# A change to a kernel

A Trainium2 kernel in Tile. Each change is traced through the code before it is run; then its result is given, and at the end why.

## The inputs

From the reference program:

~~~python
D_MODEL = 1024
BATCH = 1
SEQ = 1024
DEPTH = 1
GRID_W = 64
CTX_LEN = 256
HEAD_DIM = 64
A_HEADS = 8
A_KV_HEADS = 2
A_GROUPS = A_HEADS // A_KV_HEADS
B_HEADS = 8
B_KV_HEADS = 2
B_GROUPS = B_HEADS // B_KV_HEADS
WINDOW = 128
BLOCK = 128
ROPE_THETA = 10000.0
D_FF = 2816
CONV_WIDTH = 3
LN_EPS = 1e-5
QK_EPS = 1e-6
N_MOD = 6
DEEPNORM_ALPHA = (2.0 * DEPTH) ** 0.25
DEEPNORM_BETA = (8.0 * DEPTH) ** -0.25
OFF_QA = 0
OFF_KA = OFF_QA + A_HEADS * HEAD_DIM
OFF_VA = OFF_KA + A_KV_HEADS * HEAD_DIM
OFF_QB = OFF_VA + A_KV_HEADS * HEAD_DIM
OFF_KB = OFF_QB + B_HEADS * HEAD_DIM
OFF_VB = OFF_KB + B_KV_HEADS * HEAD_DIM
OFF_GA = OFF_VB + B_KV_HEADS * HEAD_DIM
OFF_GB = OFF_GA + D_MODEL
IN_COLS = OFF_GB + D_MODEL
kernel_name = "hybrid_window_axial_gqa_convffn_dit_layer"
_drawn_inputs = setup_inputs
def setup_inputs(seed: int = 0) -> dict:
    key = jax.random.key(seed)
    ks = jax.random.split(key, 24)
    f32 = jnp.float32
    def normal(k, shape, scale):
        return jax.random.normal(k, shape, f32) * scale
    L = DEPTH
    return {
        "x": normal(ks[0], (BATCH, SEQ, D_MODEL), 1.0),
        "c": normal(ks[1], (BATCH, D_MODEL), 1.0),
        "ctx": normal(ks[2], (BATCH, CTX_LEN, D_MODEL), 1.0),
        "c_ctx": normal(ks[3], (D_MODEL,), 1.0),
        "w_mod": normal(ks[4], (L, D_MODEL, N_MOD * D_MODEL), 0.5 * D_MODEL ** -0.5),
        "b_mod": normal(ks[5], (L, N_MOD * D_MODEL), 0.02),
        "w_in": normal(ks[6], (L, D_MODEL, IN_COLS), D_MODEL ** -0.5),
        "b_in": normal(ks[7], (L, IN_COLS), 0.02),
        "attn_sink": normal(ks[8], (L, A_HEADS), 0.5),
        "q_norm_g": 1.0 + normal(ks[9], (L, HEAD_DIM), 0.05),
        "k_norm_g": 1.0 + normal(ks[10], (L, HEAD_DIM), 0.05),
        "w_branch_a": normal(ks[11], (L, A_HEADS * HEAD_DIM, D_MODEL), (A_HEADS * HEAD_DIM) ** -0.5),
        "w_branch_b": normal(ks[12], (L, B_HEADS * HEAD_DIM, D_MODEL), (B_HEADS * HEAD_DIM) ** -0.5),
        "w_out": normal(ks[13], (L, D_MODEL, D_MODEL), DEEPNORM_BETA * D_MODEL ** -0.5),
        "ln1_g": 1.0 + normal(ks[14], (L, D_MODEL), 0.05),
        "ln1_b": normal(ks[15], (L, D_MODEL), 0.02),
        "w_up": normal(ks[16], (L, D_MODEL, 2 * D_FF), D_MODEL ** -0.5),
        "conv_w": normal(ks[17], (L, CONV_WIDTH, 2 * D_FF), CONV_WIDTH ** -0.5),
        "conv_b": normal(ks[18], (L, 2 * D_FF), 0.02),
        "w_down": normal(ks[19], (L, D_FF, D_MODEL), DEEPNORM_BETA * D_FF ** -0.5),
        "ln2_g": 1.0 + normal(ks[20], (L, D_MODEL), 0.05),
        "ln2_b": normal(ks[21], (L, D_MODEL), 0.02),
    }
def setup_inputs(seed=0):
    import zlib
    import numpy as np
    out = dict(_drawn_inputs(seed))
    spreads = {}
    factors = {'ctx': 8.0,
     'c_ctx': 4.175,
     'b_mod': 6.204,
     'b_in': 8.0,
     'attn_sink': 8.0,
     'q_norm_g': 8.0,
     'k_norm_g': 8.0,
     'w_branch_a': 3.036,
     'ln1_b': 2.857,
     'conv_b': 8.0,
     'ln2_b': 2.756}
    for name, (base, spread) in spreads.items():
        noise = np.random.default_rng([zlib.crc32(name.encode()), seed]).standard_normal(out[name].shape)
        drawn = base * np.exp(spread * noise) if base else spread * noise
        out[name] = jnp.asarray(drawn.astype(out[name].dtype))
    for name, factor in factors.items():
        out[name] = (out[name] * factor).astype(out[name].dtype)
    return out
~~~

## The kernel

This version passes the check below. Parts that the changes do not touch are left out, as marked.

~~~python
from contextlib import ExitStack
import concourse.bass as bass
import concourse.tile as tile
from concourse import mybir
from concourse._compat import with_exitstack
F32 = mybir.dt.float32
R32 = mybir.dt.float32r
AF = mybir.ActivationFunctionType
ALU = mybir.AluOpType
AX = mybir.AxisListType
P = 128
D = 1024
# ... lines 13 to 15 left out
NT = 8
HD = 64
# ... lines 18 to 24 left out
HALF = 512
# ... lines 26 to 39 left out
LN2_S = slice(0, 512), slice(512, 768), slice(768, 1024)
# ... lines 41 to 58 left out
LN1_S = slice(0, 512), slice(512, 768), slice(768, 1024)
# ... lines 60 to 70 left out
):
    nc = tc.nc
    PSUM = bass.MemoryType.PSUM
    def split(src, hi, lo, hi_eng, lo_eng):
        if hi_eng is nc.scalar:
            nc.scalar.copy(hi, src)
        elif hi_eng is nc.gpsimd:
            nc.gpsimd.tensor_scalar(out=hi, in0=src, scalar1=1.0, scalar2=0.0, op0=ALU.mult, op1=ALU.add)
        else:
            hi_eng.tensor_copy(hi, src)
        lo_eng.tensor_tensor(out=lo, in0=src, in1=hi.bitcast(F32), op=ALU.subtract)
# ... lines 82 to 89 left out
    identr = ctile([P, P], R32, "identr")
# ... lines 91 to 123 left out
    qp = tc.alloc_tile_pool(name="qp", bufs=1, side="right", reuse_waits="tile")
    maskr = qp.tile([P, 2, P], R32, tag="mask", name="maskr")
# ... lines 126 to 129 left out
    ropet = ht("ropet", (P, 2, NT, HD))
    ropec, ropes = ropet[:, 0], ropet[:, 1]
    gcol = ph1.tile([P, 2, HD], F32, tag="gcol", name="gcol")
# ... lines 133 to 136 left out
    def wsplit(wr, nm, le="vector"):
        wh = ph1.tile([P, 512], R32, tag="wp", name=f"wh{nm}", bufs=8)
        wl = ph1.tile([P, 512], R32, tag="wp", name=f"wl{nm}", bufs=8)
        split(wr, wh, wl, nc.scalar, getattr(nc, le))
# ... lines 141 to 148 left out
    def spread_load(src, n, engs):
        rows[n] = ht(f"row{n}")
        hput(f"row{n}")
        for m, eng in enumerate(engs):
# ... lines 153 to 189 left out
    def modulate(k):
        last = k + 1 == KT
        if k:
            if not last:
                w0.append([ph1.tile([P, 512], R32, tag="wp", name=f"w{a}qb{k + 1}", bufs=8) for a in "hl"])
# ... lines 195 to 197 left out
        hh = hTp.tile([P, T], R32, tag="hT", name=f"hh{k}", bufs=16)
        hl = hTp.tile([P, T], R32, tag="hT", name=f"hl{k}", bufs=16)
# ... lines 200 to 206 left out
        if k == 0:
            product(1, 0)
            w = [ph1.tile([P, 512], R32, tag="wp", name=f"w{a}qb0", bufs=8) for a in "hl"]
            split(wr1[0], *w, nc.vector, nc.gpsimd)
            w0.append(w)
            high(slice(0, HALF))
            high(slice(HALF, T))
            product(0, 1)
            low(slice(0, HALF))
            product(1, 1)
            low(slice(HALF, T))
            w0.append(wsplit(wr1[1], "qb1"))
        else:
            high(slice(0, T))
# ... lines 221 to 223 left out
            low(slice(0, T))
# ... lines 225 to 236 left out
    acc = [acc_tile(f"q1acc{t}") for t in range(NT)]
# ... lines 238 to 243 left out
    for k in range(KT):
# ... lines 245 to 254 left out
        for a in (0, 4):
            ts = [slice(t * P, (t + 1) * P) for t in range(a, a + 4)]
            if k == KT - 1:
                for t, s in enumerate(ts):
                    mm3(acc[a + t], (h[0][:, s], h[1][:, s]), w, False, True)
                continue
            for t, s in enumerate(ts):
                nc.tensor.matmul(acc[a + t], h[0][:, s], w[0], start=k == 0, stop=False)
                nc.tensor.matmul(acc[a + t], h[0][:, s], w[1], start=False, stop=False)
            for t, s in enumerate(ts):
# ... lines 265 to 281 left out
    def bc(ap, H):
        return ap.unsqueeze(1).to_broadcast([P, H, HD])
    def rope(eng, dst, src, H, cs, sn, nm, t1=None, t2=None):
        if t1 is None:
            t1, t2 = pw(f"rt1{nm}"), pw(f"rt2{nm}")
        eng.tensor_tensor(out=t1.rearrange("p (h d) -> p h d", d=HD), in0=src.rearrange("p (h d) -> p h d", d=HD),
                          in1=bc(cs, H), op=ALU.mult)
# ... lines 289 to 302 left out
    def rms_square(x3, sq):
        nc.scalar.activation(sq.rearrange("p (h d) -> p h d", d=HD), x3, AF.Square)
    def rms_scale(x3, H, nm, sq, ss=None, late=False):
        if not late:
            rms_square(x3, sq)
        if ss is None:
            ss = ph1.tile([P, 8], F32, tag="ss", name=f"ss{nm}", bufs=4)[:, 0:H]
        nc.vector.tensor_reduce(out=ss, in_=sq.rearrange("p (h d) -> p h d", d=HD), axis=AX.X, op=ALU.add)
        nc.vector.tensor_scalar(out=ss, in0=ss, scalar1=1.0 / HD, scalar2=QK_EPS, op0=ALU.mult, op1=ALU.add)
        if not late:
            rms_power(ss, H)
        return ss
    def rms_power(ss, H):
        nc.gpsimd.tensor_tensor(out=ss, in0=ss, in1=mhalf[:, 0:H], op=ALU.pow)
    def rms_apply(x3, H, ss):
        nc.vector.tensor_tensor(out=x3, in0=x3, in1=ss.unsqueeze(2).to_broadcast([P, H, HD]), op=ALU.mult)
    def q_evac(br, t, acc, bias):
        if t % 2 == 0:
            Q[br, t] = ht(f"Q{br}_{t}", (P, 2, 512))
        qq = Q[br, t - t % 2]
        q = qq[:, t % 2]
        if br == 0:
            nc.vector.scalar_tensor_tensor(out=q, in0=acc, scalar=0.125, in1=bias, op0=ALU.mult, op1=ALU.add)
        else:
            nc.vector.tensor_tensor(out=q, in0=acc, in1=bias, op=ALU.add)
    def qtile(br, t):
        return Q[br, t - t % 2][:, t % 2]
    def qpost(br, t):
        q = qtile(br, t)
        q3 = q.rearrange("p (h d) -> p h d", d=HD)
        if br == 0:
            def r0():
                rope(nc.gpsimd if t % 3 == 2 else nc.vector, q, q, 8, ropec[:, t], ropes[:, t], f"q0_{t}")
            return [r0]
        st = {}
        def s1():
            st["tb"] = ph1.tile([P, 2, HD], F32, tag="tb", name=f"tbq{t}", bufs=4)
            gfold(st["tb"], 0, t, nc.gpsimd)
            rms_square(q3, sqq[0][:, t % 2])
        def s1b():
            rms_scale(q3, 8, f"q{t}", sqq[0][:, t % 2], pqs[:, t], True)
            if t == NT - 1:
                sqq.clear()
                hput("sqq")
        def s1c():
            rms_power(pqs[:, t], 8)
            nc.gpsimd.tensor_scalar(out=nqs[:, t], in0=pqs[:, t], scalar1=-1.0, scalar2=0.0, op0=ALU.mult, op1=ALU.add)
        def s2():
            tb = st["tb"]
            rope(nc.gpsimd if t % 3 == 2 else nc.vector, q, q, 8, tb[:, 0], tb[:, 1], f"q1_{t}")
        return [s1, s1b, s1c, s2]
    sqq = [ht("sqq", (P, 2, 512))]
    for t in range(NT):
        q_evac(1, t, acc[t], bias_qb)
    KL, KC, VT = [], [], []
    def kv_alloc():
        KL.extend(ht(f"KL{h}", dt=R32) for h in range(4))
        KC.append(ht("KC", (P, 4, NC), R32))
        VT.extend(ht(f"VT{t}", (P, 2, 4, P), R32) for t in range(5))
    def kv_post(t, kv):
        st = {}
        kb = kv[:, 128:256].rearrange("p (h d) -> p h d", d=HD)
        def s1():
            vt = VT[t // 2][:, t % 2]
            v3 = kv[:, 256:512].rearrange("p (h d) -> p h d", d=HD)
            nc.scalar.copy(vt[:, :, 0:HD], v3)
            tp = pw(f"ktp{t}")
            st["tp"] = tp = [tp[:, n * P:(n + 1) * P] for n in range(4)]
            st["ss"] = rms_scale(kb, 2, f"k{t}", tp[3])
            if t < NT:
                st["tb"] = ph1.tile([P, 2, HD], F32, tag="tb", name=f"tbk{t}", bufs=4)
                gfold(st["tb"], 1, t, nc.vector)
                rope(nc.vector, kv[:, 0:128], kv[:, 0:128], 2, ropec[:, t], ropes[:, t], f"ka{t}", tp[0], tp[1])
            nc.gpsimd.tensor_tensor(out=vt[:, :, HD:P], in0=v3, in1=vt[:, :, 0:HD].bitcast(F32), op=ALU.subtract)
        def s2():
            rms_apply(kb, 2, st["ss"])
            tp = st["tp"]
            if t < NT:
                tb = st["tb"]
                rope(nc.vector, kv[:, 128:256], kv[:, 128:256], 2, tb[:, 0], tb[:, 1], f"kb{t}", tp[2], tp[3])
            else:
                nc.gpsimd.tensor_tensor(out=kb, in0=kb, in1=bc(gcol[:, 1], 2), op=ALU.mult)
            st["ks"] = ks = pw(f"ks{t}", (P, 4, P), R32)
            k3 = kv[:, 0:256].rearrange("p (h d) -> p h d", d=HD)
            split(k3, ks[:, :, 0:HD], ks[:, :, HD:P], nc.vector, nc.vector)
        def s3():
            ks = st["ks"]
            tr = acc_tile(f"ktr{t}", R32).rearrange("p (h q) -> p h q", h=4)
            for h in range(4):
                nc.tensor.transpose(tr[:, h], ks[:, h], identr)
            if t < NT:
                for h in range(4):
                    (nc.vector.tensor_copy if t == NT - 1 else nc.scalar.copy)(KL[h][:, t * P:(t + 1) * P], tr[:, h])
            else:
                nc.scalar.copy(KC[0][:, :, (t - NT) * P:(t - NT + 1) * P], tr)
        return [s1] + [lambda: None] * GAP + [s2, s3]
    data = mybir.DependencyInfo(mybir.DependencyClass.Sync, mybir.DependencyReason.DATA)
    class Unit:
        def __init__(self, br, i, g):
            self.br, self.i, self.g = br, i, g
            self.id = f"{br}_{i}_{g}"
            if br == 1:
                self.k0, self.w, self.nc_ = 0, T, 2
                self.kt = list(range(10))
            else:
                w = [j for j in (i - 1, i, i + 1) if 0 <= j < NT]
                self.k0, self.w, self.nc_ = w[0] * P, len(w) * P, 1
                self.kt = w + [8, 9]
            self.n = br * 2 * NT + i * 2 + g
        def qprep(self, mk=None):
            nm = self.id
            q3 = qtile(self.br, self.i)[:, self.g * 256:(self.g + 1) * 256].rearrange("p (h d) -> p h d", d=HD)
            qs = qp.tile([P, 4, P], R32, tag="qs", name=f"qs{nm}", bufs=1)
            split(q3, qs[:, :, 0:HD], qs[:, :, HD:P], nc.gpsimd, nc.gpsimd)
            tr = (mk or pt_tile)(f"qtr{nm}", R32)
            for h in range(4):
                nc.tensor.transpose(tr[:, h * P:(h + 1) * P], qs[:, h], identr)
            q1 = qp.tile([P, 512], R32, tag="q1", name=f"q1{nm}", bufs=2)
            q2 = qp.tile([P, 512], R32, tag="q2", name=f"q2{nm}", bufs=2)
            nc.scalar.copy(q1, tr)
            nc.sync.dma_start(q2[0:HD].bitcast(F32), q1[HD:P].bitcast(F32))
            nc.sync.dma_start(q2[HD:P].bitcast(F32), q1[0:HD].bitcast(F32))
            self.q = q1, q2
        def qk(self, o, h, ks, stop=True):
            hs = slice(h * P, (h + 1) * P)
            nc.tensor.matmul(o, self.q[0][:, hs], ks, start=True, stop=False)
            nc.tensor.matmul(o, self.q[1][:, hs], ks, start=False, stop=stop)
        def begin(self):
            self.nm = small(f"nm_{self.id}", (P, 4))
            self.sm = small(f"sm_{self.id}", (P, 4))
            self.other = negsink[:, self.g * 4:self.g * 4 + 4]
        def qscale(self, t):
            return t[:, self.i, self.g * 4:self.g * 4 + 4]
        def lat(self, h):
            kh = self.br * 2 + self.g
            s = None if self.w == 256 and h in S1 else s_tile(f"s{self.id}_{h}")
            if s is None:
                s = pt_tile(f"s{self.id}_{h}")
                self.qk(s[:, 0:256], h, KL[kh][:, self.k0:self.k0 + 256], False)
                if self.i == 0:
                    nc.tensor.matmul(s[:, 128:256], identr, maskr[:, 1], start=False, stop=True)
                else:
                    nc.tensor.matmul(s[:, 0:128], identr, maskr[:, 0], start=False, stop=True)
                self.qk(s[:, 256:512], h, KC[0][:, kh])
                o = s
            elif self.br == 1:
                for c in (0, 512):
                    self.qk(s[:, c:c + 512], h, KL[kh][:, c:c + 512])
                o = s
            else:
                w = self.w
                l = s[:, 512 - w:512]
                self.qk(l, h, KL[kh][:, self.k0:self.k0 + w], False)
                if w == 384:
                    nc.tensor.matmul(l.rearrange("p (a b) -> p a b", b=P)[:, 0::2, :], identr, maskr,
                                     start=False, stop=True)
                elif self.i == 0:
                    nc.tensor.matmul(l[:, 128:256], identr, maskr[:, 1], start=False, stop=True)
                else:
                    nc.tensor.matmul(l[:, 0:128], identr, maskr[:, 0], start=False, stop=True)
                self.qk(s[:, 512:512 + NC], h, KC[0][:, kh])
                o = s[:, 512 - w:512 + NC]
            hs = slice(h, h + 1)
            if self.br:
                row, out = self.p[:, h, 0:NK], self.p[:, h, 0:T]
            else:
                n = self.w + NC
                if h == 0:
                    nc.gpsimd.tensor_scalar(out=self.p[:, :, n], in0=sinkb[:, self.g * 4:self.g * 4 + 4], scalar1=-1.0,
                                            scalar2=0.0, op0=ALU.mult, op1=ALU.add)
                row, out = (self.p[:, h, 0:m] for m in (n + 1, n))
            nc.vector.tensor_scalar(out=out, in0=o, scalar1=self.qscale(nqs)[:, hs] if self.br else -1.0,
                                    scalar2=self.other[:, hs], op0=ALU.mult, op1=ALU.min, accum_out=self.nm[:, hs])
            nc.scalar.activation(row, row, AF.Exp, bias=self.nm[:, hs], scale=-1.0, accum_out=self.sm[:, hs])
            if h == 3:
                self.bits = p_tile(self, f"pb{self.id}", R32)
                self.owner = nc.scalar.copy(self.bits[:, 3, NK + 1:NK + 2], onec).ins.name
        def cxp(self, h0):
            kh = self.br * 2 + self.g
            s = pt_tile(f"sx{self.id}_{h0}")
            for n, h in enumerate((h0, h0 + 1)):
                self.qk(s[:, n * NC:(n + 1) * NC], h, KC[0][:, kh])
            for n, h in enumerate((h0, h0 + 1)):
                hs = slice(h, h + 1)
                nc.vector.tensor_scalar(out=self.p[:, h, T:NK], in0=s[:, n * NC:(n + 1) * NC], scalar1=self.qscale(nqs)[:, hs],
                                        scalar2=FBIG, op0=ALU.mult, op1=ALU.min, accum_out=self.other[:, hs])
        def norm(self):
            nc.vector.reciprocal(self.sm, self.sm)
        def rows(self):
            tr = pt_tile(f"str{self.id}")
            nc.tensor.transpose(tr[0:4, 0:P], self.sm, ident)
            self.rb = att.tile([P, 2, P], F32, tag="rb", name=f"rb{self.id}", bufs=2)
            row = self.rb[0:4, 0]
            if self.br:
                nc.vector.reciprocal(row, tr[0:4, 0:P])
            else:
                nc.scalar.copy(row, tr[0:4, 0:P])
            dn = dpool.tile([4, P], F32, tag=f"dn{self.id}", name=f"dn{self.id}")
            tokens.append(f"dn{self.id}")
            nc.sync.dma_start(dn, row)
            for a in range(2):
                nc.sync.dma_start(self.rb[a * HD:(a + 1) * HD],
                                  dn.rearrange("(b a) q -> a b q", a=2)[a].partition_broadcast(HD))
        def score_steps(self):
            steps = [lambda h=h: self.lat(h) for h in range(4)]
            if not self.br:
                return steps + [self.norm]
            steps.insert(2, lambda: self.cxp(2))
            return steps
        def context(self):
            self.begin()
            self.p = p_tile(self, f"p{self.id}")
            if self.br:
                self.other = small(f"nmc_{self.id}", (P, 4))
                self.cxp(0)
        def value_steps(self):
            nm, kt = self.id, self.kt
            vh = self.br * 2 + self.g
            last = self.id == f"1_{NT - 1}_1"
            parts = {}
            def tr_step(n):
                tr = pt_tile(f"ptr{nm}_{n}", R32)
                for h in range(4):
                    i = nc.tensor.transpose(tr[:, h * P:(h + 1) * P], self.bits[:, h, n * P:(n + 1) * P], identr)
                    tc.add_manual_dep(i.ins, self.owner, data, reason="the row's words are read under another type")
                tr = tr.bitcast(F32)
                hi = att.tile([P, 512], R32, tag="pth", name=f"pth{nm}_{n}", bufs=4)
                lo = att.tile([P, 512], R32, tag="ptl", name=f"ptl{nm}_{n}", bufs=4)
                pooled = n in POOL_LO[self.br] and not last and (self.br or 2 <= 2 * self.i + self.g < 2 * NT - 3)
                if pooled:
                    rw = side_tile()
                    nc.scalar.copy(rw, tr)
                    split(rw, hi, lo, nc.gpsimd, nc.gpsimd)
# ... lines 536 to 549 left out
            def out_step():
                av = self.av
                up = att.tile([HD, 512], F32, tag="up", name=f"up{nm}", bufs=1)
                ot = att.tile([P, 2, P], F32, tag="ot", name=f"ot{nm}", bufs=1)
                if last:
                    low = av
                    nc.scalar.copy(up, av[HD:P])
                else:
                    low = side_tile()
                    nc.scalar.copy(low, av)
                    nc.gpsimd.tensor_scalar(out=up, in0=low[HD:P], scalar1=1.0, scalar2=0.0, op0=ALU.mult, op1=ALU.add)
                oe = nc.gpsimd if (self.br or self.i >= NT - 2) and not last else nc.vector
                for h in range(2):
                    oe.tensor_tensor(out=ot[h * HD:(h + 1) * HD],
                                     in0=low[0:HD].rearrange("p (a b q) -> p a b q", b=2, q=P)[:, :, h],
# ... lines 565 to 567 left out
                qs = slice((self.i % 4) * P, (self.i % 4 + 1) * P)
                split(ot, otile(self.br, hf, 0, self.g)[:, :, qs], otile(self.br, hf, 1, self.g)[:, :, qs],
# ... lines 570 to 603 left out
    units = [Unit(br, i, g) for br in (0, 1) for i in range(NT) for g in range(2)]
# ... lines 605 to 608 left out
    def fetch_raw():
        while raws[0] < len(rawq) and raws[0] - raws[1] < RAWB:
# ... lines 611 to 620 left out
            if NT in tiles:
# ... lines 622 to 624 left out
    def prefetch(gi, k):
# ... lines 626 to 634 left out
        nm, src, tiles = groups[gi]
# ... lines 636 to 640 left out
        if cx is not None:
            nc.scalar.activation(cx, cx, AF.Identity, bias=modx[:, k:k + 1], scale=modx[:, 8 + k:9 + k])
            c = [ph1.tile([P, NC], R32, tag="ch", name=f"c{a}{k}", bufs=4) for a in "hl"]
            split(cx, *c, nc.vector, nc.vector)
# ... lines 645 to 670 left out
    def gate(f, hf):
        ps = acc_tile(f"g{f}_{hf}")
        s = slice(hf * HALF, (hf + 1) * HALF)
        for k in range(KT):
            h, l = ready["g", f][k // 4]
            n = slice(k % 4 * P, (k % 4 + 1) * P)
# ... lines 677 to 687 left out
    queue = [qpost(1, t) for t in range(NT)]
# ... lines 689 to 717 left out
    for n, (gi, k) in enumerate(order):
# ... lines 719 to 737 left out
        nm, src, tiles = groups[gi]
# ... lines 739 to 742 left out
        for t in tiles:
            if t < NT:
                s = slice(t * P, (t + 1) * P)
                a = hT[k][0][:, s], hT[k][1][:, s]
            else:
                s = slice((t - NT) * P, (t - NT + 1) * P)
# ... lines 749 to 751 left out
        if k == KT - 1:
            for t in sorted(tiles, key=lambda t: (t < NT, t)):
# ... lines 754 to 775 left out
    def otile(br, hf, hl, g):
        key = br, hf, hl, g
        if key not in O:
            O[key] = opool.tile([P, 2, HALF], R32, tag="O", name="O%d%d%d%d" % key, bufs=12)
# ... lines 780 to 795 left out
    def small(name, shape):
        return att.tile(list(shape), F32, tag=name.split("_")[0], name=name,
# ... lines 798 to 812 left out
    def branch_steps(br, wsrc, halves, wpool, engs, f2s=range(4)):
        steps = []
        w = {}
        def ld(f, key):
            r = wpool.tile([P, 4, P], F32, tag="wraw", name=f"rwb{br}_{key}", bufs=2)
            nc.sync.dma_start(r, wsrc[f // 2][:, (f % 2) * 4:(f % 2) * 4 + 4])
            if br and f % 2:
                both = ht(f"wf{f}", (P, 2, 512), R32)
                h, l = (both[:, a].rearrange("p (a b) -> p a b", b=P) for a in (0, 1))
            else:
                h, l = (wpool.tile([P, 4, P], R32, tag=f"w{a}", name=f"{a}wb{br}_{key}", bufs=1) for a in "hl")
            split(r, h, l, *engs)
# ... lines 825 to 838 left out
        for n, f in enumerate(fs):
# ... lines 840 to 845 left out
    def done(br, i, g):
        if g and i % 2:
            hput(f"Q{br}_{i - 1}")
        if g and i == NT - 1:
            hput(f"KL{br * 2}", f"KL{br * 2 + 1}")
# ... lines 851 to 853 left out
    for u in range(nu + 1):
# ... lines 855 to 865 left out
        for hf, (u0, u1) in enumerate(FILL):
# ... lines 867 to 874 left out
        for lst, of, sp in ((ss, 0.0, SPAN[u >= 17]), (vs, VOFF, VSPAN), (fs, 0.0, 1.0)):
            for n, st_ in enumerate(lst):
# ... lines 877 to 891 left out
    def weight(src, nm, n=8, tag="w", he=None, le=None, rtag="raw"):
# ... lines 893 to 898 left out
        if tag is None:
            h, l = (ht(f"{a}{nm}", (P, n, P), R32) for a in "hl")
        else:
            pool = wq if tag == "w" else post
            h, l = (pool.tile([P, 8, P], R32, tag=tag, name=f"{a}{nm}", bufs=4)[:, 0:n] for a in "hl")
        split(r, h, l, he or nc.gpsimd, le or nc.gpsimd)
# ... lines 905 to 913 left out
    qp.release()
# ... lines 915 to 925 left out
    def hsl(hf):
        return slice(hf * HALF, (hf + 1) * HALF)
# ... lines 928 to 947 left out
    def merge(f, parts=(slice(0, T),)):
        m = bT[0, f]
        mh, ml = ht(f"mh{f}", dt=R32), ht(f"ml{f}", dt=R32)
        for s in parts:
            nc.vector.tensor_tensor(out=m[:, s], in0=m[:, s], in1=bT[1, f][:, s], op=ALU.add)
            split(m[:, s], mh[:, s], ml[:, s], nc.scalar, nc.vector)
# ... lines 954 to 958 left out
    for f in range(2, KT):
# ... lines 960 to 963 left out
        for hs in halves:
# ... lines 965 to 967 left out
            for j in range(4):
                k = (f % 2) * 4 + j
                for m, hf in enumerate(hs):
# ... lines 971 to 973 left out
        merge(f, [slice(hs[0] * HALF, (hs[-1] + 1) * HALF) for hs in halves])
# ... lines 975 to 1022 left out
    def ln_steps(zs, zq, s, nm, emit, first, gap, gap1, gap2, each, pm=2, order=range(KT)):
# ... lines 1024 to 1027 left out
        def stat_mm(t):
# ... lines 1029 to 1032 left out
            ts = slice(s.start + t * P, s.start + (t + 1) * P)
# ... lines 1034 to 1050 left out
        def cast():
            both = sml(f"bc{nm}") if 2 * w <= HALF else None
            for i, a in enumerate("rm"):
# ... lines 1054 to 1068 left out
        return lead + [(HALF / 0.8 if lead else first, stats), (gap, diags), (gap1, cast)] + [(gap2 if n == 0 else each, lambda f=f: apply(f))
                                                for n, f in enumerate(order)]
# ... lines 1071 to 1083 left out
    def emit1(f, s):
        hf = s.start // HALF
        w = s.stop - s.start
        c = slice(s.start - hf * HALF, s.stop - hf * HALF)
        if c.start == 0:
            tp["B", f, hf] = ht(f"B{f}_{hf}", (P, 2, HALF), R32)
# ... lines 1090 to 1111 left out
    def build(k):
        (b11, b21), (b12, b22) = [[z[:, a] for a in (0, 1)] for z in (zt_[k, 0], tp["v", k])]
        st = {}
        def parts(a, e):
            for p in "hl":
                tp[a + p, k] = ht(f"T{a}{p}_{k}", (P, 2, HALF), R32)
# ... lines 1118 to 1141 left out
    def ring(name, shape, dt=R32, which=None):
# ... lines 1143 to 1145 left out
    def wring(src, nm, n=8, le=None, which=None):
# ... lines 1147 to 1149 left out
        split(r, h, l, nc.scalar, le or (nc.gpsimd if npair[0] % 4 else nc.vector))
# ... lines 1151 to 1186 left out
    def dsrc(p, k):
        w = w_dn[k], w_dn[NH + k]
        lo, hi = slice(0, 4), slice(4, 8)
# ... lines 1190 to 1193 left out
    def dload(p, k, mk):
# ... lines 1195 to 1197 left out
        pool, tag, bufs = (post, "raw", 3) if n < 3 else (*xs[n - 3], 1)
# ... lines 1199 to 1204 left out
        h, l = (mk(f"{a}d{p}_{k}", (P, 2, HALF), R32) for a in "hl")
        split(r, h, l, nc.scalar, nc.vector)
# ... lines 1207 to 1243 left out
    def up_mm(j, gv, slices):
        ps, w, done = up_start(j, gv)
        for s in slices:
# ... lines 1247 to 1250 left out
            c = slice(s.start - hf * HALF, s.stop - hf * HALF)
# ... lines 1252 to 1256 left out
    def conv_in(j, gv):
        if gv == 0:
            hslot[f"c0_{j}"] = pool, tag = cs[j % 2]
# ... lines 1260 to 1279 left out
    for si, s in enumerate(LN1_S):
# ... lines 1281 to 1285 left out
    cs = [hfree.pop(0) for _ in range(2)]
# ... lines 1287 to 1340 left out
    def pairs(j, *names):
        for n in names:
# ... lines 1343 to 1346 left out
            t = wtile[j, n] = pool.tile([P, 2, HALF], R32, tag=tag, name=f"w{n}_{j}", bufs=4)
            split(wsrc.pop((j, n)), t[:, 0], t[:, 1], nc.scalar, getattr(nc, UE[list(prods).index(n)]))
    def prod(j, n, o, start, stop):
        w = wtile.pop((j, n))
        for k in range(4):
            c = slice(k * P, (k + 1) * P)
# ... lines 1353 to 1356 left out
    lohalf, hihalf = slice(0, HALF), slice(HALF, T)
    def up_tile(j):
# ... lines 1359 to 1362 left out
        pool, tag = cs[j % 2]
# ... lines 1364 to 1399 left out
    hfree += cs
# ... lines 1401 to 1427 left out
    d3, evict, after = [], [], []
    h0, h1 = hsl(0), hsl(1)
    def product(p):
        tags = sides[nside[0] % 2]
        nside[0] += 1
        acc = [ps4.tile([P, HALF], F32, tag=f"r{n}", name=f"p{p}_{f}") for f, n in enumerate(tags)]
        for k in range(NH):
# ... lines 1435 to 1443 left out
            for f in range(4):
                c = slice(f * P, (f + 1) * P)
# ... lines 1446 to 1524 left out
    def tok(f):
# ... lines 1526 to 1528 left out
        for t in range(nt):
            ts = slice(t * P, (t + 1) * P)
            nc.tensor.matmul(st[:, t:t + 1], z[:, ts], onec, start=False, stop=True, skip_group_check=True)
        for t in range(nt):
            ts = slice(t * P, (t + 1) * P)
# ... lines 1534 to 1538 left out
        for t in range(nt):
            ts = slice(t * P, (t + 1) * P)
            nc.tensor.matmul(st[:, nt + t:nt + t + 1], pr[2 + f // 4][:, f % 4, ts], onec, start=False, stop=True,
                             skip_group_check=True)
    def last_mm(o, f, r, ks):
        q = slice(r.start - HALF, r.stop - HALF)
        c = slice(f * P, (f + 1) * P)
        for k in ks:
# ... lines 1547 to 1550 left out
    yl = [pst(n, f"yl{f}")[:, 0:w] for f, n in enumerate(yb)]
# ... lines 1552 to 1563 left out
    for f, done_ in enumerate(((7,), (0,), (1,), (2, 3))):
# ... lines 1565 to 1586 left out
    for t, a in OTO:
# ... lines 1588 to 1594 left out
        ts = slice(s.start + t * P, s.start + (t + 1) * P)
# ... lines 1596 to 1605 left out
def _arrange(i):
    import numpy as np
    def A(a):
        return np.ascontiguousarray(a)
    x = np.asarray(i["x"])[0]
    ctx = np.asarray(i["ctx"])[0]
    w_mod = np.asarray(i["w_mod"])[0]
    w_in = np.asarray(i["w_in"])[0]
    b_in = np.asarray(i["b_in"])[0]
    w_up = np.asarray(i["w_up"])[0]
    w_dn = np.asarray(i["w_down"])[0]
    qa = np.arange(0, 512)
    qb = np.arange(768, 1280)
    kv = np.concatenate([np.arange(512, 640), np.arange(1280, 1408), np.arange(640, 768), np.arange(1408, 1536)])
    def col(v):
        return np.asarray(v).reshape(-1, P).T
    def tiles(w):
        k, n = w.shape
        return w.reshape(k // P, P, n // P, P).transpose(2, 1, 0, 3)
    def pair(w):
        t = tiles(w)
        return t.reshape(4, 2, P, 4, P).transpose(0, 2, 1, 3, 4).reshape(4, P, 8, P)
    up = tiles(w_up)
    up = np.stack([up[:NF], up[NF:]], 1).reshape(2 * NF, P, 8, P)
    dn = w_dn.reshape(NF, P, 8, P)
    cw = np.asarray(i["conv_w"])[0]
    pos = np.arange(T)
    inv = (np.float32(10000.0) ** (-np.arange(16, dtype=np.float32) / np.float32(16))).astype(np.float32)
    ar = (pos // GRID).astype(np.float32)[:, None] * inv
    ac = (pos % GRID).astype(np.float32)[:, None] * inv
    cs = np.concatenate([np.cos(ar), np.cos(ar), np.cos(ac), np.cos(ac)], 1).astype(np.float32)
    sn = np.concatenate([-np.sin(ar), np.sin(ar), -np.sin(ac), np.sin(ac)], 1).astype(np.float32)
    qi = np.arange(P)[:, None]
    ki = np.arange(P)[None, :]
    big = np.float32(-(2.0 ** 100))
    mask = np.concatenate([np.where(ki >= qi, np.float32(0), big), np.where(ki <= qi, np.float32(0), big)], 1)
    a = dict(
        xT=A(x.T).reshape(KT, P, T),
        ctxT=A(ctx.T).reshape(KT, P, NC),
        c_row=A(np.asarray(i["c"])[0]),
        cc_row=A(np.asarray(i["c_ctx"])),
        wmodT=A(w_mod.T).reshape(48, P, D),
        bmod=A(col(np.asarray(i["b_mod"])[0])),
        w_kv=A(w_in[:, kv]).reshape(KT, P, 512),
        w_qa=A(w_in[:, qa]).reshape(KT, P, 512),
        w_qb=A(w_in[:, qb]).reshape(KT, P, 512),
        w_g=A(tiles(w_in[:, 1536:])),
        b_kv=A(b_in[kv]),
        b_qa=A(b_in[qa]),
        b_qb=A(b_in[qb]),
        b_g=A(col(b_in[1536:])),
        sink=A(np.asarray(i["attn_sink"])[0]),
        qg=A(np.asarray(i["q_norm_g"])[0]),
        kg=A(np.asarray(i["k_norm_g"])[0]),
        w_a=A(pair(np.asarray(i["w_branch_a"])[0])),
        w_b=A(pair(np.asarray(i["w_branch_b"])[0])),
        w_out=A(tiles(np.asarray(i["w_out"])[0])),
        ln1=A(np.concatenate([col(np.asarray(i["ln1_g"])[0]), col(np.asarray(i["ln1_b"])[0])], 1)),
        ln2=A(np.concatenate([col(np.asarray(i["ln2_g"])[0]), col(np.asarray(i["ln2_b"])[0])], 1)),
        ln2_row=A(np.stack([np.asarray(i["ln2_g"])[0], np.asarray(i["ln2_b"])[0]])).reshape(2, 2, HALF),
        w_up=A(up),
        conv=A(cw.reshape(3, 2 * NF, P).transpose(2, 1, 0)),
        convb=A(col(np.asarray(i["conv_b"])[0])),
        w_dn=A(dn),
        rope_c=A(cs.reshape(NT, P, HD).transpose(1, 0, 2)),
        rope_s=A(sn.reshape(NT, P, HD).transpose(1, 0, 2)),
        ident_in=np.eye(P, dtype=np.float32),
        mask_in=A(mask),
    )
    return a
def _assemble(got):
    import numpy as np
    got = np.asarray(got)
    s = LN2_S[-1].start
    r = np.empty((T, KT, P), got.dtype)
    r[:s] = got[:, :, :s].transpose(2, 0, 1)
    r[s:] = got[:, :, s:].reshape(KT, P, -1, P).transpose(2, 1, 0, 3).reshape(T - s, KT, P)
    return r.reshape(1, T, D)
def kernel(**inputs):
    import concourse.bacc as _bacc
    import concourse.tile as _tile
    from concourse import mybir as _mybir
    from concourse.bass_utils import run_bass_kernel_spmd as _run
    nc = _bacc.Bacc("TRN2", target_bir_lowering=False, num_devices=1)
    arrays, args = {}, {}
    for name, a in _arrange(inputs).items():
        arrays[f"in_{name}_dram"] = a
        args[name] = nc.dram_tensor(f"in_{name}_dram", a.shape, _mybir.dt.from_np(a.dtype), kind="ExternalInput").ap()
    out = nc.dram_tensor("out_0_dram", (KT, P, T), _mybir.dt.float32, kind="ExternalOutput").ap()
    with _tile.TileContext(nc) as tc:
        layer_kernel(tc, out=out, **args)
    r = _run(nc, [arrays], core_ids=[0])
    return _assemble(r.results[0]["out_0_dram"])
~~~

## The check

Each version is built for the chip and then run in the instruction-level simulator with its race detector on. The run must end, and the outputs must be finite and agree with the reference within bounds. A version can fail by a data race, a semaphore race, a deadlock, NaN or inf, wrong values, a read of memory that it has not written, or a refusal by the build. The simulator fills memory that was never written with NaN and refuses most reads of bytes that still belong to an earlier tile. Tile gives a tile its slot at its first write; tiles of one tag take their slots in the order in which the code first writes them, while other ready work may be reordered; a deadlock over slots is found when the kernel is built.

## Change 1, to the kernel above

~~~diff
--- before.py
+++ after.py
@@ -384,7 +384,11 @@
                 nc.gpsimd.tensor_tensor(out=kb, in0=kb, in1=bc(gcol[:, 1], 2), op=ALU.mult)
             st["ks"] = ks = pw(f"ks{t}", (P, 4, P), R32)
             k3 = kv[:, 0:256].rearrange("p (h d) -> p h d", d=HD)
-            split(k3, ks[:, :, 0:HD], ks[:, :, HD:P], nc.vector, nc.vector)
+            if 4 <= t < NT:
+                split(k3[:, 0:2], ks[:, 0:2, 0:HD], ks[:, 0:2, HD:P], nc.vector, nc.vector)
+                split(k3[:, 2:4], ks[:, 2:4, HD:P], ks[:, 2:4, 0:HD], nc.vector, nc.vector)
+            else:
+                split(k3, ks[:, :, 0:HD], ks[:, :, HD:P], nc.vector, nc.vector)
         def s3():
             ks = st["ks"]
             tr = acc_tile(f"ktr{t}", R32).rearrange("p (h q) -> p h q", h=4)
@@ -427,6 +431,11 @@
             hs = slice(h * P, (h + 1) * P)
             nc.tensor.matmul(o, self.q[0][:, hs], ks, start=True, stop=False)
             nc.tensor.matmul(o, self.q[1][:, hs], ks, start=False, stop=stop)
+        def qk_rows(self, s, h, k):
+            q = [t[:, h * P:(h + 1) * P] for t in self.q]
+            for n, (c, a, o) in enumerate(((1, 1, 0), (0, 0, 0), (1, 1, 1), (0, 0, 1), (1, 0, 0), (0, 1, 1))):
+                r, cs = slice(a * HD, (a + 1) * HD), slice(c * HALF, (c + 1) * HALF)
+                nc.tensor.matmul(s[:, cs], q[o][r], k[r, cs], start=n < 2, stop=n > 3)
         def begin(self):
             self.nm = small(f"nm_{self.id}", (P, 4))
             self.sm = small(f"sm_{self.id}", (P, 4))
@@ -446,8 +455,7 @@
                 self.qk(s[:, 256:512], h, KC[0][:, kh])
                 o = s
             elif self.br == 1:
-                for c in (0, 512):
-                    self.qk(s[:, c:c + 512], h, KL[kh][:, c:c + 512])
+                self.qk_rows(s, h, KL[kh])
                 o = s
             else:
                 w = self.w
~~~

### Trace

1. The diff, hunk by hunk.
 - `kv_post.s2`: for `4 <= t < NT` the one split of `k3` becomes two. Heads 0:2 keep high words in `ks[..., 0:HD]`; heads 2:4 put high words in `HD:P` and low words in `0:HD`. The tile `ks{t}` keeps its shape (P, 4, P).
 - New `qk_rows`: six matmuls with 64-row operands from `self.q[0]`, `self.q[1]` and `k`, writing `s[:, 0:512]` and `s[:, 512:1024]`.
 - `lat`, branch 1: the loop over `c in (0, 512)` calling `qk` (four matmuls of 128 rows) becomes one `qk_rows(s, h, KL[kh])`.
 No pool, tag or tile is added.

2. Which heads are swapped? `k3 = kv[:, 0:256]` as (h d) has heads 0,1 from columns 0:128 (`ka`) and heads 2,3 from 128:256 (`kb`). `_arrange` orders `kv` as 512:640 (branch A keys) then 1280:1408 (branch B keys). In `lat`, `kh = self.br * 2 + self.g`, so branch 1 reads KL[2] and KL[3], and branch 0 reads KL[0] and KL[1]. Only branch B keys are swapped. The branch 0 paths, which still use `self.qk(... KL[kh] ...)`, see the old layout.

3. Which tokens are swapped? s3 transposes `ks[:, h]` and copies to `KL[h][:, t * P:(t + 1) * P]`. For t=3 the columns are 384:512, with the old layout. For t=4 they are 512:640 and for t=7 896:1024, with the new one. The boundary is exactly column 512, which is `c == 1` with `HALF = 512`. For t=8,9 the destination is KC and the `else` arm keeps the old layout, which `cxp` and branch 0's `qk` on `KC[0][:, kh]` read.

4. Is every byte of `ks` written before the transpose? At t=4, `ks[:, 0:2, 0:HD]` and `ks[:, 0:2, HD:P]` come from the first split, and `ks[:, 2:4, HD:P]` and `ks[:, 2:4, 0:HD]` from the second. That is all 4 x 128 columns. Inside `split`, `lo_eng.tensor_tensor(... in1=hi.bitcast(F32))` reads the `hi` just written in the same call, so the swapped argument order subtracts the right words. Sources and outputs are SBUF tiles, all spanning partitions from 0, with shape [P, 2, 64] on each side. The back-to-back VectorE read-after-write is the hazard the Trainium skill's VectorE page says needs a semaphore; both accesses go through pool tiles, and the dependence is the same tracked pair as in the old single split. The operands are legal.

5. Contents after transposing. For columns 0:512 of KL[2]: rows 0:64 = kh, rows 64:128 = kl. For columns 512:1024: rows 0:64 = kl, rows 64:128 = kh. In `qprep`, `qs[:, :, 0:HD]` is high, so q1 rows 0:64 = qh and rows 64:128 = ql. The two DMAs swap halves: q2 rows 0:64 = ql, rows 64:128 = qh.

6. The six trips by hand (c, a, o):
 - n=0 (1,1,0): bank 1 of s, rows 64:128, q1 = ql, k = kh: ql·kh, start.
 - n=1 (0,0,0): bank 0, rows 0:64, q1 = qh, k = kh: qh·kh, start.
 - n=2 (1,1,1): bank 1, rows 64:128, q2 = qh: qh·kh.
 - n=3 (0,0,1): bank 0, rows 0:64, q2 = ql: ql·kh.
 - n=4 (1,0,0): bank 1, rows 0:64, q1 = qh, k = kl: qh·kl, stop.
 - n=5 (0,1,1): bank 0, rows 64:128, q2 = qh, k = kl: qh·kl, stop.
 Each bank gets qh·kh + ql·kh + qh·kl. Each product occurs once, and no column half is crossed with the wrong layout.

7. Flags. `start=n < 2` gives one start to each bank, at n=0 and n=1; `stop=n > 3` gives one stop each, at n=4 and n=5. The Trainium skill's PSUM page says a first_mm clears bits of its own 2 KiB bank over the written quadrants. 512 fp32 is one bank, and the old loop wrote the same 512-column pieces, so n=1's clear does not touch bank 1. M is 128, so all quadrants are written by every matmul of the group. Interleaving the two groups is sound.

8. What is lost? The old pair of matmuls also gave ql·kl. Low words are the residue of the high word's rounding, so the lost term is a product of two residues and second order. The spread of the gains (factor 8 on each of `q_norm_g` and `k_norm_g`) makes branch B scores large, hundreds. Is an absolute shift in the exponent then visible? A typical term before the attention scale is about 64 in size. If the high word keeps about 12 bits, each residue product is near 64·2^-24, or 4e-6, and 64 such terms of mixed sign stay near 3e-5. The format's exact width is not stated by the Trainium skill, so this is an estimate, but the margin is wide. Wrong values are not indicated.

9. Operand legality. `q[o][r]` is [64, 128] and `k[r, cs]` is [64, 512], both starting at partition 0 or both at 64, since the same `r` slices both. Starts 0 and 64 are allowed row tile positions. The output starts at partition 0, with 512 columns. The dtype is R32 on both sides as before.

10. Row tiles and banks. The PSUM page warns that two TensorE writes from different row tiles into one bank × quadrant at the same time collide, and queue order alone is not protection. Adjacent pairs: n=0/n=1 use rows 64 and 0 in banks 1 and 0; n=1/n=2 banks 0 and 1; n=2/n=3 banks 1 and 0; n=3/n=4 share rows 0:64, banks 0 and 1; n=4/n=5 banks 1 and 0. No adjacent pair shares a bank.
 Same bank with different rows occurs twice: n=2 then n=4, and n=3 then n=5. Can n=4 overlap n=2? n=4 uses the same row tile as n=3, so it streams after n=3, and the TensorE page states that matmuls start and end in program order; n=2 began before n=3 with the same 512 columns. Can n=5 overlap n=3? n=5 may not start before n=4, and n=4 queues behind n=3 on rows 0:64. Both pairs have a full 512-column stream between them.

11. Could scheduling break that order? n=4 writes the columns n=2 wrote, so it stays behind n=2. n=3 could slip behind n=4 only if it were not ready: it reads `q2[0:HD]`, filled by the first DMA on sync, while n=2 reads `q2[HD:P]`, filled by the second. The earlier-issued DMA feeds n=3. A late completion of that one is possible since DMAs are unordered, but a wait for it would then sit on the in-order queue ahead of n=4. Only a reordering at build time could matter, and nothing printed makes n=3 ready later. A small risk remains, along with how strictly the checker treats row tiles.

12. Neighbours. The next head's n=0 (rows 64:128) follows n=5 on the same rows, and its tile comes from `s_tile`, whose reuse waits on the readers. VectorE's `tensor_scalar` over `in0=o` reads both banks and so depends on n=4 and n=5 as their last writers. `cxp` uses 128-row matmuls in another PSUM tile. The matmul count per head goes from 4 to 6; no slot is held in a new order, so no slot cycle appears.

13. Weighing. Layout, token boundary, head selection, product set and flags agree. The riskiest new access is n=5 into bank 0 from rows 64:128 after n=3 from rows 0:64. It is closed by the tuple order, which puts `(1, 0, 0)`, a matmul on n=3's rows, between them. The remaining doubt is a bank-conflict report or a builder objection to the 64-row operands. The forecast is a pass.

Verdict before the run: it passes the check (chance of passing: 77 in 100).

### Result

The version failed with a data race.

~~~text
PsumBankConflict: PSUM bank conflict (core 0): PE WRITE(s1_0_0_0_4977) and the earlier PE WRITE(s1_0_0_0_4977) both use PSUM bank 4, partitions 0-31, and nothing orders them: the earlier instruction is PE instruction #2286 and engine PE is only synchronized with PE instructions through #2270. PSUM collision: two Tensor Engine matmuls from different row tiles (stationary operands at SBUF partitions 64 and 0, tiling mode 64x128) write the same PSUM bank quadrant (partitions 0-127 and 0-127) without ordering. The PE array runs different row tiles of one tiling mode concurrently; on trn2 this is NRT error 1004 (PSUM_COLLISION) at 4 or more fp32 columns per matmul and silently wrong sums at 1-2 columns.
Prior Instruction I-4980 :  PE Matmult wait:S[DMAHW3_49]>=592 out=[dt.float32@s1_0_0_0_4977_set+512:[[1024, 128], [1, 512]]] in=[dt.float32r@KL2_2132_set+66048:[[1024, 64], [1, 512]], dt.float32r@q21_0_0_4814_set+32768:[[512, 64], [1, 128]]] start_tensor_calc=False stop_tensor_calc=False tile_size=(64, 128) tile_position=(64, 0) 
Current Instruction I-4982 :  PE Matmult out=[dt.float32@s1_0_0_0_4977_set+512:[[1024, 128], [1, 512]]] in=[dt.float32r@KL2_2132_set+512:[[1024, 64], [1, 512]], dt.float32r@q11_0_0_4813_set:[[512, 64], [1, 128]]] start_tensor_calc=False stop_tensor_calc=True tile_size=(64, 128) tile_position=(0, 0) 
~~~

## Trying a fix

The message names two writes of head 0 of unit `1_0_0` into bank 4. I-4980 reads `KL2` at +66048, which is 64 rows of 1024 plus 512: partition 64, column 512, with `q2`. That is trip n=2, `(1, 1, 1)`. I-4982 reads `KL2` at +512 with `q1` from partition 0: n=4, `(1, 0, 0)`. Both write `s` at +512. Queue order is all that lies between them: PE is at #2286, synchronized only through #2270. Step 10 met this pair and let the stream of n=3 stand for ordering. Trips n=3 and n=5 repeat the slip in bank 0. The tuple list of `qk_rows` set it off. The repair must keep two row tiles of one mode out of each bank's group. Changing the decomposition there does that without extra PSUM tiles or waits.

~~~diff
--- before.py
+++ after.py
@@ -434,7 +434,8 @@
         def qk_rows(self, s, h, k):
             q = [t[:, h * P:(h + 1) * P] for t in self.q]
-            for n, (c, a, o) in enumerate(((1, 1, 0), (0, 0, 0), (1, 1, 1), (0, 0, 1), (1, 0, 0), (0, 1, 1))):
-                r, cs = slice(a * HD, (a + 1) * HD), slice(c * HALF, (c + 1) * HALF)
-                nc.tensor.matmul(s[:, cs], q[o][r], k[r, cs], start=n < 2, stop=n > 3)
+            full, low, high = slice(0, P), slice(0, HD), slice(HD, P)
+            for n, (c, o, r) in enumerate(((1, 0, full), (0, 1, full), (1, 1, high), (0, 0, low))):
+                cs = slice(c * HALF, (c + 1) * HALF)
+                nc.tensor.matmul(s[:, cs], q[o][r], k[r, cs], start=n < 2, stop=n > 1)
         def begin(self):
             self.nm = small(f"nm_{self.id}", (P, 4))
~~~

A 128-row matmul supplies both cross products in each bank. One 64-row matmul then adds qh·kh, from partition 64 in bank 1 and from partition 0 in bank 0. No bank's group has two row tiles of the 64-row mode, and the two halves that may overlap write different banks. The three products and one start per bank remain. The new risk is a checker that also refuses 128-row against 64-row neighbours; the message limits its rule to one tiling mode. Chance of passing: 88 in 100.

The patched version passed the check.

The run confirms that the race is gone and that the checker accepts a 128-row matmul followed by a 64-row one in the same bank; the patched version was not run on a chip. The patch cures the fault, in bank 0 too, and keeps the swapped key layout and the three products. It gives up four of the six 64-row matmuls; only the last two, in different banks, may still overlap as row tiles. Two sentences before the run need correcting. #2286 is the earlier of the two instructions in the message, I-4980, and not the place that PE has reached. Keeping the row tiles out of each bank's group was also not the only possible repair: a real synchronization between them, or separate banks, would meet the rule too.

## Why change 1 failed

The deciding rule is in the message and on the Trainium skill's PSUM page: different row tiles of one tiling mode may not write one bank at the same time, and software must synchronize them. Queue order does not count. Before the change, these scores came from `qk`, whose 128-row operands make no separate row tiles.

The failing version was not run on a chip. The skill reports measured collisions between row tiles; whether this pair, with `(0, 0, 1)` between its two matmuls on the current instruction's rows, would collide was not tried.

The trace in hindsight. Step 10 went wrong. It found the very pair, n=2 then n=4, quoted the warning that queue order is not protection, then closed the pair with queue order: "n=4 uses the same row tile as n=3, so it streams after n=3". That is an argument from timing, with no wait behind it. Matmuls that start and end in program order may still overlap in between; the TensorE page says so for matmuls in distinct row groups. Step 10's closing claim, that both pairs have a full 512-column stream between them, is therefore false as well: n=3 may run together with n=2, and n=4 together with n=5. The printed tuple was enough: bank 1 receives `a` = 1, 1, 0 and bank 0 receives 0, 0, 1, and nothing in the loop makes a later matmul wait for an earlier one to complete; the DMA wait that the message shows on n=2 comes before it, not between n=2 and n=4.

Step 13 repeats the error by letting the tuple order close n=5 after n=3. Step 10's count, "occurs twice", was also short: n=0 with n=4 and n=1 with n=5 meet in one bank from different row tiles too. The patched version has none of these pairs. The layout, product and flag counts in steps 2 to 7 hold when recounted against the code.

To carry over. When a change cuts matmul operands to part of the 128 rows, list the row tile of every write to each PSUM bank; if two row tiles of one tiling mode meet in one bank and quadrant, require a real synchronization between them, move one to another bank, or change the decomposition so that they no longer meet there, and do not accept an intervening matmul or program order as synchronization.
